# A change to a kernel

A Trainium2 kernel in Tile for eight cores. Each change is traced through the code before it is run; then its result is given, and at the end why.

## The inputs

From the reference program:

~~~python
D_MODEL = 1024
BATCH = 1
SEQ = 256
DEPTH = 2
N_MIXERS = 2
N_EVEN_LAYERS = (DEPTH + 1) // 2
N_ODD_LAYERS = DEPTH // 2
MLSTM_HEADS = 4
MLSTM_DV = D_MODEL // MLSTM_HEADS
MLSTM_DQK = MLSTM_DV // 2
MLSTM_QK_WIDTH = 2 * MLSTM_HEADS * MLSTM_DQK
MLSTM_V_WIDTH = MLSTM_HEADS * MLSTM_DV
MLSTM_PROJ = MLSTM_QK_WIDTH + 2 * MLSTM_V_WIDTH + 2 * MLSTM_HEADS
MLSTM_CHUNK = 64
CONV_WIDTH = 4
FGATE_BIAS_LO = 3.0
FGATE_BIAS_HI = 6.0
DIFF_HEADS = 8
DIFF_HEAD_DIM = D_MODEL // (2 * DIFF_HEADS)
DIFF_V_DIM = 2 * DIFF_HEAD_DIM
DIFF_QK_WIDTH = 2 * DIFF_HEADS * DIFF_HEAD_DIM
DIFF_PROJ = 2 * DIFF_QK_WIDTH + DIFF_HEADS * DIFF_V_DIM
Q_BLOCK = 128
NUM_BUCKETS = 32
REL_MAX_DISTANCE = 128
D_FF = 3584
N_EXPERTS = 8
TOP_K = 2
MOE_BLOCK = 256
NORM_EPS = 1e-6
SUBLN_EPS = 1e-5
kernel_name = 'mlstm_diffattn_moe_hybrid'
~~~

The reference program's inputs, by name, type and shape, before any split over the cores:

~~~text
x: bfloat16 [1, 256, 1024]
rel_bias_table: bfloat16 [32, 16]
mlstm_norm: bfloat16 [1, 1024]
mlstm_w_in: bfloat16 [1, 1024, 3080]
mlstm_conv_w: bfloat16 [1, 4, 1024]
mlstm_conv_b: bfloat16 [1, 1024]
mlstm_b_igate: bfloat16 [1, 4]
mlstm_b_fgate: bfloat16 [1, 4]
mlstm_head_norm: bfloat16 [1, 1024]
mlstm_w_out: bfloat16 [1, 1024, 1024]
diff_norm: bfloat16 [1, 1024]
diff_w_in: bfloat16 [1, 1024, 3072]
diff_lambda_q1: bfloat16 [1, 64]
diff_lambda_k1: bfloat16 [1, 64]
diff_lambda_q2: bfloat16 [1, 64]
diff_lambda_k2: bfloat16 [1, 64]
diff_subln: bfloat16 [1, 128]
diff_w_out: bfloat16 [1, 1024, 1024]
ffn_norm: bfloat16 [1, 1024]
ffn_w_gate: bfloat16 [1, 1024, 3584]
ffn_w_up: bfloat16 [1, 1024, 3584]
ffn_w_down: bfloat16 [1, 3584, 1024]
moe_norm: bfloat16 [1, 1024]
moe_w_router: bfloat16 [1, 1024, 8]
moe_b_router: bfloat16 [1, 8]
moe_w_gate: bfloat16 [1, 8, 1024, 3584]
moe_w_up: bfloat16 [1, 8, 1024, 3584]
moe_w_down: bfloat16 [1, 8, 3584, 1024]
final_norm: bfloat16 [1024]
~~~

## The kernel

This version passes the check below. Parts that the changes do not touch are left out, as marked.

~~~python
import math
import numpy as np
import concourse.bass as bass
from concourse import mybir
from concourse.dve_ops import TENSOR_MUL_SAT
F16 = mybir.dt.float16
BF = mybir.dt.bfloat16
F32 = mybir.dt.float32
I32 = mybir.dt.int32
ALU = mybir.AluOpType
ACT = mybir.ActivationFunctionType
AX = mybir.AxisListType
DBG = None
RING = 15
WARM = (14, 6, 24)
C8 = ("core_a", "core_b", "hbm")
C4 = ("core_b", "hbm")
G8 = [list(range(8))]
LAM_INIT = 0.8 - 0.6 * math.exp(-0.3)
def input_shard_spec():
    return {
        "mlstm_head_norm": (None, C8),
# ... lines 23 to 32 left out
def _bucket_onehot():
    n = np.arange(256)
    nf = np.maximum(n, 1).astype(np.float32)
    large = 16 + (np.log(nf / np.float32(16)) / np.float32(math.log(8.0)) * 16).astype(np.int32)
    large = np.minimum(large, 31)
    b = np.where(n < 16, n, large)
    oh = np.zeros((32, 512), np.float32)
    for j in range(256):
        oh[b[255 - j], j] = 1.0
    return oh
def kernel(tc, ins, outs):
    nc = tc.nc
    V, S, T, P, SY = nc.vector, nc.scalar, nc.tensor, nc.gpsimd, nc.sync
    from contextlib import ExitStack
    ctx = ExitStack()
    with ctx:
# ... lines 49 to 54 left out
        def tl(name, shape, dt):
            return sb.tile(shape, dt, name=name, tag=name)
        def tw(name, shape, dt, bufs=1, tag=None):
            return pool[0].tile(shape, dt, name=name, tag=tag or name, bufs=bufs)
        def pt(shape, dt=F32):
            n = int(np.prod(shape[1:]))
            t = ps[0].tile([128, 512 if dt == F32 else 1024], dt, name="b1", tag="b1")
            v = t[0:shape[0], 0:n]
            if len(shape) == 3:
                v = v.rearrange("p (a b) -> p a b", a=shape[1])
            return v
        def ring():
            return rp.tile([128, 4096], BF, name="w", tag="w")
        def v3(t, a, b, k, p=128):
            return t[0:p, a:b].rearrange("p (k n) -> p k n", k=k)
        def dbg(name, ap):
            if DBG is not None:
                DBG(name, ap)
        pid = SY.partition_id()
        hd = pid // 2
        vpar = V.partition_id() % 2
        cf = np.zeros((128, 256), np.float32)
# ... lines 77 to 86 left out
        ET = mybir.EngineType
# ... lines 88 to 91 left out
        xt = tw("xt", [128, 2, 1024], BF)
        xv = ins["x"][0].rearrange("(t p) d -> p t d", p=128)
        SY.dma_start(out=xt[:, 0, :], in_=xv[:, 0, :])
        S.dma_start(out=xt[:, 1, :], in_=xv[:, 1, :])
        chh = tl("chh", [128, 896], F16)
        S.dma_start(out=chh[:, 0:128], in_=ch_dram[:, 0:128])
        idh, idrh, su, iot = (chh[:, a:b] for a, b in ((0, 128), (128, 256), (256, 384), (384, 896)))
        ct = tw("ct", [128, 256], F32)
        prow = [tl("prow%d" % i, [32 + 32 * i, 128], BF) for i in range(2)]
        pc = [tl("pc%d" % i, [128, 32 + 32 * i], F32) for i in range(2)]
        for t in prow:
            V.memset(t[:], 0.0)
        nprow = [0, 0]
        PC = {}
        def addrow(eng, i, key, ap, n):
            a = nprow[i]
            eng.dma_start(out=prow[i][a:a + n, :], in_=ap)
            PC[key] = i, a
            nprow[i] += n
        addrow(S, 0, "mlstm_norm", ins["mlstm_norm"][0].rearrange("(r p) -> r p", p=128), 8)
        addrow(S, 0, "head_norm", ins["mlstm_head_norm"][0:1, :], 1)
        ppid = P.partition_id()
        phd = ppid // 2
        w_in = ins["mlstm_w_in"][0].rearrange("(k p) n -> p k n", p=128)
        wg = tl("wg", [128, 8, 5], BF)
        SY.dma_start(out=wg[:], in_=w_in[:, :, bass.ds(hd + 3072, 5)])
        gb = tl("gb", [128, 2], BF)
        P.dma_start(out=gb[:, 0:1], in_=ins["mlstm_b_igate"][0:1, bass.ds(phd, 1)].to_broadcast([128, 1]))
        P.dma_start(out=gb[:, 1:2], in_=ins["mlstm_b_fgate"][0:1, bass.ds(phd, 1)].to_broadcast([128, 1]))
        P.dma_start(out=ct[:], in_=cf_dram[:, :])
        P.dma_start(out=chh[:, 128:896], in_=ch_dram[:, 128:896])
        for k in ("ffn_norm", "diff_norm", "moe_norm"):
            addrow(P, 1, k, ins[k][0].rearrange("(r p) -> r p", p=128), 8)
        addrow(P, 1, "final_norm", ins["final_norm"][:].rearrange("(r p) -> r p", p=128), 8)
        addrow(P, 1, "subln", ins["diff_subln"][0:1, :], 1)
        wA = ring()
        wB = ring()
        wq, wk, wo = (v3(wA, i * 1024, (i + 1) * 1024, 8) for i in range(3))
        wout1 = wA[:, 3072:4096]
        wv = v3(wB, 0, 2048, 8)
        SY.dma_start(out=wq, in_=w_in[:, :, bass.ds(hd * 128, 128)])
        cwv = ins["mlstm_conv_w"][0].rearrange("j (s n) -> j s n", s=2)
        addrow(SY, 0, "cwq", cwv[:, 0, bass.ds(hd * 128, 128)], 4)
        addrow(SY, 0, "cwk", cwv[:, 1, bass.ds(hd * 128, 128)], 4)
        addrow(SY, 0, "cbq", ins["mlstm_conv_b"][0:1, bass.ds(hd * 128, 128)], 1)
        addrow(SY, 0, "cbk", ins["mlstm_conv_b"][0:1, bass.ds(hd * 128 + 512, 128)], 1)
        SY.dma_start(out=wk, in_=w_in[:, :, bass.ds(hd * 128 + 512, 128)])
        SY.dma_start(out=wo, in_=w_in[:, :, bass.ds(pid * 128 + 2048, 128)])
        SY.dma_start(out=wv, in_=w_in[:, :, bass.ds(hd * 256 + 1024, 256)])
        xo = tw("xo", [32, 1024], BF)
        SY.dma_start(out=xo[:], in_=ins["x"][0, bass.ds(pid * 32, 32), :])
        SY.dma_start(out=wout1, in_=ins["mlstm_w_out"][0])
        fg, fu = (v3(ring(), 0, 3584, 8) for _ in range(2))
        fd = v3(ring(), 0, 4096, 4, 112)
        SY.dma_start(out=fg, in_=ins["ffn_w_gate"][0].rearrange("(k p) n -> p k n", p=128))
        SY.dma_start(out=fu, in_=ins["ffn_w_up"][0].rearrange("(k p) n -> p k n", p=128))
        SY.dma_start(out=fd, in_=ins["ffn_w_down"][0].rearrange("(k p) n -> p k n", p=112))
        tab = tl("tab", [32, 2], BF)
        P.dma_start(out=tab[:], in_=ins["rel_bias_table"][:, :])
        oh = tl("oh", [32, 512], F16)
        P.dma_start(out=oh[:], in_=oh_dram[:, :])
        lamv = tl("lamv", [128, 4, 64], BF)
        for i, k in enumerate(("diff_lambda_q1", "diff_lambda_k1", "diff_lambda_q2", "diff_lambda_k2")):
            P.dma_start(out=lamv[:, i, :], in_=ins[k][0:1, :].to_broadcast([128, 64]))
        wD = ring()
        dw = wD[:, 0:3072].rearrange("p (k i n) -> p k i n", k=8, i=3)
        d_in = ins["diff_w_in"][0].rearrange("(k p) n -> p k n", p=128)
        wout2 = wD[:, 3072:4096]
        wr = tl("wr", [128, 8, 8], BF)
        eo = ppid // 4 * 4
        ex = 4 - eo
        wrv = ins["moe_w_router"][0].rearrange("(k p) n -> p k n", p=128)
        br = tl("br", [128, 8], BF)
        for i, o in enumerate((eo, ex)):
            P.dma_start(out=wr[:, :, i * 4:(i + 1) * 4], in_=wrv[:, :, bass.ds(o, 4)])
            P.dma_start(out=br[:, i * 4:(i + 1) * 4], in_=ins["moe_b_router"][0:1, bass.ds(o, 4)].to_broadcast([128, 4]))
        dep = mybir.DependencyInfo(mybir.DependencyClass.Sync, mybir.DependencyReason.DATA)
        def after(d, gate):
            if gate is not None:
                tc.add_manual_dep(d.ins, gate.ins.name, dep, reason="stream")
        def load_dw(gate):
            for i in range(3):
                after(SY.dma_start(out=dw[:, :, i, :], in_=d_in[:, :, bass.ds(pid * 128 + i * 1024, 128)]), gate)
        def load_wout2(gate):
            after(SY.dma_start(out=wout2, in_=ins["diff_w_out"][0]), gate)
        chunks = [None] * 24
        nxt = [0]
        def load_half(gate):
# ... lines 180 to 185 left out
            if j < 4:
                w = ins["moe_w_up" if j % 2 else "moe_w_gate"][0, e].rearrange("(k p) n -> p k n", p=128)
                fs = slice(0, 512) if j < 2 else slice(512, 896)
                d = SY.dma_start(out=chunks[i][:, h * 4:h * 4 + 4, :], in_=w[:, h * 4:h * 4 + 4, fs])
            else:
                w = ins["moe_w_down"][0, e].rearrange("(k p) n -> p k n", p=128)
                m = 5 if e == 3 else 4
                ks = slice(m, 7) if h else slice(0, m)
                d = SY.dma_start(out=chunks[i][:, ks, :], in_=w[:, ks, (j - 4) * 512:(j - 3) * 512])
            after(d, gate)
        def loads(n, gate=None):
            for _ in range(min(n, 48 - nxt[0])):
                load_half(gate)
        loads(2)
        ones_b = tl("ones_b", [128, 128], BF)
        V.memset(ones_b[:], 1.0)
        ones_h = tl("ones_h", [128, 128], F16)
        V.memset(ones_h[:], 1.0)
        ones_f = tl("ones_f", [128, 256], F32)
        V.memset(ones_f[:], 1.0)
        EPS = [1e-6, 1e-5, 1e-18]
        epst = tl("epst", [128, 3], F32)
        for i, v in enumerate(EPS):
            V.memset(epst[:, i:i + 1], v)
        mneg = ct[:, 0:128]
        def warm(n):
            w_ = pt([128, 256])
            for _ in range(n):
                T.matmul(w_, ones_b[:], wz[:], start=True, stop=True)
        wz = tl("wz", [128, 256], BF)
        V.memset(wz[:], 0.0)
        warm(34)
        ss = tw("ss", [128, 2], F32)
        junk = tw("junk", [128, 1024], F16)
        S.activation(junk[:], xt[:, 0, :], ACT.Square, accum_out=ss[:, 0:1])
        junk2 = tw("junk2", [128, 1024], F16)
        V.tensor_tensor_reduce(out=junk2[:], in0=xt[:, 1, :], in1=xt[:, 1, :], op0=ALU.mult, op1=ALU.add, scale=1.0, scalar=0.0, accum_out=ss[:, 1:2])
        idb = tl("idb", [128, 128], BF)
        V.tensor_copy(idb[:], idh)
        def col(key, i=0):
            t, a = PC[key]
            return pc[t][:, a + i:a + i + 1]
        def cols(key, n=8):
            t, a = PC[key]
            return pc[t][:, a:a + n]
        def params(i):
            n = 32 + 32 * i
            pp = pt([128, n], BF)
            T.transpose(pp, prow[i][:], idb[0:n, 0:n])
            V.tensor_copy(pc[i][:], pp)
        def rsqrt(out, tmp, in_, scale, eps):
            S.activation(tmp, in_, ACT.Ln, bias=epsc(eps), scale=scale)
            return S.activation(out, tmp, ACT.Exp, scale=-0.5)
        def epsc(eps):
            return epst[:, EPS.index(eps):EPS.index(eps) + 1]
        ms = tw("ms", [128, 2], F32)
        rs1 = tw("rs1", [128, 2], F32)
        rsqrt(rs1[:], ms[:], ss[:], 1.0 / 1024, 1e-6)
        xs = tw("xs", [128, 2, 1024], F16)
        h1 = tw("h1", [128, 8, 256], F16)
        for t in range(2):
            V.tensor_scalar(xs[:, t, :], xt[:, t, :], rs1[:, t:t + 1], None, ALU.mult)
        params(0)
        for k0, n, act in ((0, 3, 0), (3, 3, 1), (6, 2, 0)):
            tp = pt([128, 4, 256], F16)
            for k in range(n):
                for t in range(2):
                    T.transpose(tp[:, k, t * 128:(t + 1) * 128], xs[:, t, (k0 + k) * 128:(k0 + k + 1) * 128], idh)
            for k in range(n):
                kk = k0 + k
                if act:
                    S.activation(h1[:, kk, :], tp[:, k, :], ACT.Copy, scale=col("mlstm_norm", kk))
                else:
                    V.tensor_scalar(h1[:, kk, :], tp[:, k, :], col("mlstm_norm", kk), None, ALU.mult)
        dbg("h1", h1[:])
        def mm8(out, lhs, rhs):
            for k in range(8):
                m = T.matmul(out, lhs(k), rhs(k), start=(k == 0), stop=(k == 7))
                first = m if k == 0 else first
            return first
        dgs = {}
        def mkdg(nm):
            dg = tw("dg" + nm, [128, 4, 128], F16)
            for j in range(4):
                V.tensor_scalar(dg[:, j, :], idh, col("cw" + nm, j), None, ALU.mult)
            dgs[nm] = dg
        xps = {}
        for nm in "qk":
            xps[nm] = tw("xp" + nm, [128, 260], F16)
            V.memset(xps[nm][:, 0:4], 0.0)
        mkdg("q")
        gi = pt([128, 256])
        gf = pt([128, 256])
        mm8(gf[:], lambda k: wg[:, k, 4:5].to_broadcast([128, 128]), lambda k: h1[:, k, :])
        mm8(gi[:], lambda k: wg[:, k, 0:1].to_broadcast([128, 128]), lambda k: h1[:, k, :])
        gbf = tw("gbf", [128, 2], F32)
        V.tensor_copy(gbf[:], gb[:])
# ... lines 283 to 296 left out
        MM = tw("MM", [128, 256], F32)
# ... lines 298 to 341 left out
        for t in range(2):
            vp = pt([128, 256])
            mm8(vp, lambda k: h1[:, k, t * 128:(t + 1) * 128], lambda k: wv[:, k, :])
            if t:
                S.activation(vv[:, t, :], vp, ACT.Copy)
            else:
                V.tensor_copy(vv[:, t, :], vp)
        SD0 = tw("SD0", [128, 256], F16)
        SD1 = tw("SD1", [128, 128], F16)
        KS = 128 ** -0.5
# ... lines 352 to 354 left out
        num = pt([128, 2, 256])
        def apply(dst, lhs):
            T.matmul(dst[:, 0:128], lhs(0), SD0[:, 0:128], start=True, stop=True)
            T.matmul(dst[:, 128:256], lhs(0), SD0[:, 128:256], start=True, stop=False)
            T.matmul(dst[:, 128:256], lhs(1), SD1[:], start=False, stop=True)
        apply(den[:], lambda t: ones_h[:])
        for hf in range(2):
            apply(num[:, hf, :], lambda t: vv[:, t, hf * 128:(hf + 1) * 128])
        sq = tw("sq", [128, 2, 256], BF)
        S.activation(sq[:], num[:], ACT.Square)
        ssp = pt([128, 256])
        for hf in range(2):
            T.matmul(ssp[:], ones_b[:], sq[:, hf, :], start=(hf == 0), stop=(hf == 1))
        xr = tl("xr", [128, 8, 32], F32)
        tp = pt([128, 8, 32], BF)
        for k in range(8):
            T.transpose(tp[:, k, :], xo[:, k * 128:(k + 1) * 128], idb[0:32, 0:32])
        dd = tw("dd", [128, 256], F32)
        V.scalar_tensor_tensor(dd[:], den[:], -1.0, flo[:], ALU.mult, ALU.max)
        V.tensor_tensor(dd[:], den[:], dd[:], ALU.max)
        V.scalar_tensor_tensor(dd[:], dd[:], 1e-6, dd[:], ALU.mult, ALU.mult)
        V.scalar_tensor_tensor(dd[:], ssp[:], 1.0 / 256, dd[:], ALU.mult, ALU.add)
        rr = tw("rr", [128, 256], F32)
        S.activation(dd[:], dd[:], ACT.Ln, bias=epsc(1e-18))
        V.scalar_tensor_tensor(dd[:], dd[:], -0.5, lo[:], ALU.mult, ALU.subtract)
        S.activation(rr[:], dd[:], ACT.Exp)
        g16 = tl("g16", [128, 256], F16)
        V.scalar_tensor_tensor(g16[:].unsqueeze(1), num[:, bass.ds(vpar, 1), :], col("head_norm"), rr[:].unsqueeze(1), ALU.mult, ALU.mult)
        V.tensor_copy(xr[:], tp[:])
        dbg("g16", g16[:])
        pre.__exit__(None, None, None)
        pre = tc.sbuf_pool(name="pre2", bufs=1, reuse_waits="tile")
        pool[0] = pre.__enter__()
        def alltoall_sum(emit, xin, xout, table=False, mid=None, nload=lambda g: loads(2, g)):
            rcv = [tw("rcv%d" % h, [128, 8, 128], F16) for h in range(2)]
            with tc.collective(replica_groups=G8, shared_outs=[r[:] for r in rcv], sems=2) as cc:
                for h in range(2):
                    src = tw("snd%d" % h, [128, 8, 4, 32], F16)
                    for b in range(2):
                        bank = pt([128, 2, 256])
                        for i in range(2):
                            emit(h * 4 + b * 2 + i, bank[:, i, :])
                        o_ = src[:, :, b * 2:b * 2 + 2, :].rearrange("p s t k -> p t s k")
                        i_ = bank.rearrange("p t (s k) -> p t s k", s=8)
                        if h == 0:
                            V.tensor_copy(o_, i_)
                        else:
                            last = S.activation(o_, i_, ACT.Copy)
                    cc.remote_dma_broadcast_einops(rcv[h][:], src[:].rearrange("p s t k -> p s (t k)"),
                                                   remote_sem=cc.sems[h], rearrange="R p S f -> S p R f")
                nload(last)
                if mid:
                    mid()
                warm(WARM[0])
                if table:
                    S.preload_act_table_set("natural_log_exp_and_others")
                for h in range(2):
                    cc.wait_inc(cc.sems[h], 16, acquire=[rcv[h][:]])
            for h in range(2):
                acc = pt([128, 4, 32])
                for r in range(8):
                    T.matmul(acc.rearrange("p t k -> p (t k)"), idh, rcv[h][:, r, :], start=(r == 0), stop=(r == 7))
                V.tensor_tensor(xout[:, h * 4:h * 4 + 4, :], acc, xin[:, h * 4:h * 4 + 4, :], ALU.add)
        def norm_T(x, wkey, dt=F16, eps=1e-6, then=()):
            sp = pt([128, 32])
            sq = tw("nsq", [128, 8, 32], BF)
            for h in range(2):
                S.activation(sq[:, h * 4:h * 4 + 4, :], x[:, h * 4:h * 4 + 4, :], ACT.Square)
            warm(WARM[1])
            for k in range(8):
                T.matmul(sp, ones_b[:], sq[:, k, :], start=(k == 0), stop=(k == 7))
            xw = tw("nxw", [128, 8, 32], F32)
            V.tensor_tensor(xw[:], x[:], cols(wkey).unsqueeze(2).to_broadcast([128, 8, 32]), ALU.mult)
            m_ = tw("nm", [128, 32], F32)
            r_ = tw("nr", [128, 32], F32)
            rsqrt(r_[:], m_[:], sp, 1.0 / 1024, eps)
            warm(WARM[2])
            h_ = tw("nh", [128, 8, 32], dt)
            g = V.tensor_tensor(h_[:], xw[:], r_[:].unsqueeze(1).to_broadcast([128, 8, 32]), ALU.mult)
            for f in then:
                f(g)
            return h_
        def gather(h_, ev):
            with tc.collective(replica_groups=G8, shared_outs=[ev[:]], sems=1) as cc:
                inc = cc.remote_dma_broadcast_einops(ev[:], h_[:], remote_sem=cc.sems[0], repeat="R p t k -> S p t R k")
                cc.wait_inc(cc.sems[0], inc, acquire=[ev[:]])
            return lambda k, a=0, b=8: ev[:, k, a:b, :].rearrange("p r k -> p (r k)")
        idb2 = tl("idb2", [128, 128], BF)
        bdr = nc.dram_tensor("bias_rev", [2, 512], BF)
        nlam = tl("nlam", [128, 1], F32)
        bt0 = tl("bt0", [128, 2, 128], BF)
        bt1 = tl("bt1", [128, 2, 256], BF)
        bap = bdr[:, :]
        def mid1():
            params(1)
            V.tensor_copy(idb2[:], idrh)
            bp = pt([2, 512])
# ... lines 452 to 462 left out
            V.scalar_tensor_tensor(nlam[:], lams[:, 1:2], -LAM_INIT, lams[:, 0:1], ALU.add, ALU.subtract)
        def toeplitz(g):
            for m in range(2):
                S.dma_start(out=bt0[:, m, :], in_=bass.AP(bap.tensor, m * 512 + 128, [[1, 128], [1, 128]]))
                S.dma_start(out=bt1[:, m, :], in_=bass.AP(bap.tensor, m * 512, [[1, 128], [1, 256]]))
        x1 = tl("x1", [128, 8, 32], F32)
        alltoall_sum(lambda d, o: T.matmul(o, wout1[:, d * 128:(d + 1) * 128], g16[:], start=True, stop=True), xr, x1, nload=load_dw, mid=mid1)
        dbg("x1", x1[:])
        h2 = gather(norm_T(x1, "ffn_norm", then=(load_wout2, lambda g: loads(8, g), toeplitz)), tw("ev", [128, 8, 8, 32], F16, bufs=2))
        S.preload_act_table_set("silu_and_others")
        ffn_first = []
        act = tw("act", [112, 4, 256], F16)
        for j in range(2):
            gp = pt([112, 2, 256])
            up = pt([112, 2, 256])
            for jj in range(2):
                f0 = (j * 2 + jj) * 112
                ffn_first.append(mm8(gp[:, jj, :], lambda k: fg[:, k, f0:f0 + 112], h2))
            for jj in range(2):
                f0 = (j * 2 + jj) * 112
                mm8(up[:, jj, :], lambda k: fu[:, k, f0:f0 + 112], h2)
            th = tw("fth%d" % j, [112, 2, 256], F32)
            S.activation(th[:], gp, ACT.Silu)
            V.tensor_tensor(act[:, j * 2:j * 2 + 2, :], up, th[:], ALU.mult)
        x2 = tl("x2", [128, 8, 32], F32)
        def down(d, o):
            for j in range(4):
                T.matmul(o, fd[:, j, d * 128:(d + 1) * 128], act[:, j, :], start=(j == 0), stop=(j == 3))
        alltoall_sum(down, x1, x2, table=True)
        dbg("x2", x2[:])
        h3 = gather(norm_T(x2, "diff_norm", then=(lambda g: loads(8, g),)), tw("ev", [128, 8, 8, 32], F16, bufs=2))
        qT = tw("qT", [128, 256], F16)
        kT = tw("kT", [128, 256], F16)
        v2 = tw("v2", [128, 2, 128], F16)
        p1 = pt([128, 256])
        mm8(p1[:], lambda k: dw[:, k, 0, :], h3)
        S.activation(qT[:], p1[:], ACT.Copy, scale=0.125)
        p2 = pt([128, 256])
        mm8(p2[:], lambda k: dw[:, k, 1, :], h3)
        V.tensor_copy(kT[:], p2[:])
        vps = []
        def vproj(t):
            p3 = pt([128, 128])
            mm8(p3[:], lambda k: h3(k, t * 4, t * 4 + 4), lambda k: dw[:, k, 2, :])
            vps.append(p3)
        vproj(0)
        sm = tw("sm", [128, 4], F32)
        mx = tw("mx", [128, 4], F32)
        lps = []
        for t in (1, 0):
            K = 128 * (t + 1)
            for m in range(2):
                lp = pt([128, 256])
                T.matmul(lp[:, 0:K], idb2[:], (bt1 if t else bt0)[:, m, :], start=True, stop=False)
                T.matmul(lp[:, 0:K], qT[m * 64:(m + 1) * 64, t * 128:(t + 1) * 128], kT[m * 64:(m + 1) * 64, 0:K], start=False, stop=True)
                lps.append((t, m, K, lp))
        vproj(1)
        warm(12)
        for t, m, K, lp in lps:
            i = t * 2 + m
            V.tensor_reduce(mx[:, i:i + 1], lp[:, 0:K], AX.X, ALU.max, negate=True)
        Es = {}
        for t, m, K, lp in lps:
            i = t * 2 + m
            E = tw("E%d%d" % (t, m), [128, 256], F32)
            S.activation(E[:, 0:K], lp[:, 0:K], ACT.Exp, bias=mx[:, i:i + 1], accum_out=sm[:, i:i + 1])
            Es[t, m] = E
            if m == 1:
                S.activation(v2[:, t, :], vps[t], ACT.Copy)
        oT = pt([128, 256])
        rc = tw("rc", [128, 4], F32)
        As = {}
        for t in (1, 0):
            K = 128 * (t + 1)
            V.reciprocal(rc[:, 2 * t:2 * t + 2], sm[:, 2 * t:2 * t + 2])
            V.tensor_tensor(rc[:, 2 * t + 1:2 * t + 2], rc[:, 2 * t + 1:2 * t + 2], nlam[:], ALU.mult)
            A = tw("A%d" % t, [128, 256], F16)
# ... lines 540 to 542 left out
            for kb in range(t + 1):
                T.transpose(ap_[:, kb, :], A[:, kb * 128:(kb + 1) * 128], idh)
            As[t] = ap_
        for t in (1, 0):
            AT = tw("ATs%d" % t, [128, 2, 128], F16)
            if t:
                S.activation(AT[:, 0:t + 1, :], As[t][:, 0:t + 1, :], ACT.Copy)
            else:
                V.tensor_copy(AT[:, 0:t + 1, :], As[t][:, 0:t + 1, :])
            for kb in range(t + 1):
# ... lines 553 to 556 left out
        T.matmul(osp[:], ones_b[:], osq[:], start=True, stop=True)
        warm(13)
        om = tw("om", [128, 256], F32)
        orr = tw("orr", [128, 256], F32)
# ... lines 561 to 563 left out
        o16 = tw("o16", [128, 256], F16)
        V.scalar_tensor_tensor(o16[:], oT[:], sbl[:, 0:1], orr[:], ALU.mult, ALU.mult)
        dbg("o16", o16[:])
        x3 = tl("x3", [128, 8, 32], F32)
        alltoall_sum(lambda d, o: T.matmul(o, wout2[:, d * 128:(d + 1) * 128], o16[:], start=True, stop=True), x2, x3)
        dbg("x3", x3[:])
        h4 = gather(norm_T(x3, "moe_norm", then=(lambda g: loads(48, g),)), tl("ev4", [128, 8, 8, 32], F16))
        pre.__exit__(None, None, None)
        moe = tc.sbuf_pool(name="moe", bufs=1, reuse_waits="tile")
        pool[0] = moe.__enter__()
        S.preload_act_table_set("silu_and_others")
        yT = [tw("yT%d" % i, [128, 8, 256], F16) for i in range(2)]
        ypk = [tw("ypk%d" % h, [128, 4, 768], F16) for h in range(2)]
        for i in range(2):
            P.memset(yT[i][:], 0.0)
            P.memset(ypk[i][:, :, 256:512], 0.0)
        brf = tw("brf", [128, 8], F32)
        V.tensor_copy(brf[:], br[:])
        lp = pt([128, 2, 8])
        for t in range(2):
            mm8(lp[:, t, :], lambda k: h4(k, t * 4, t * 4 + 4), lambda k: wr[:, k, :])
        h4t = tw("h4t", [128, 2, 1024], F16)
        htp = []
        for t in range(2):
            tp = pt([128, 1024], F16)
            for k in range(8):
                T.transpose(tp[:, k * 128:(k + 1) * 128], h4(k, t * 4, t * 4 + 4), idh)
            htp.append(tp)
        lg = tw("lg", [128, 2, 8], F32)
        V.tensor_tensor(lg[:], lp, brf[:].unsqueeze(1).to_broadcast([128, 2, 8]), ALU.add)
        m8 = tw("m8", [128, 2, 8], F32)
        for t in range(2):
            V.max(m8[:, t, :], lg[:, t, :])
        Mh = tw("Mh", [128, 2, 4], F16)
        V.tensor_tensor(Mh[:], lg[:, :, 0:4], m8[:, :, 1:2].to_broadcast([128, 2, 4]), ALU.is_ge)
        rk = pt([128, 3, 4])
        T.matmul(rk[:, 2, :], ones_h[:], Mh[:, 0, :], start=True, stop=False)
        T.matmul(rk[:, 2, :], ones_h[:], Mh[:, 1, :], start=False, stop=True)
        T.matmul(rk[:, 0, :], su, Mh[:, 0, :], start=True, stop=True)
        T.matmul(rk[:, 1, :], ones_h[:], Mh[:, 0, :], start=True, stop=False)
        T.matmul(rk[:, 1, :], su, Mh[:, 1, :], start=False, stop=True)
        cnt = tw("cnt", [1, 9], I32)
        V.tensor_scalar(cnt[:, 0:4], rk[0:1, 2, :], 1.0, None, ALU.max)
        r1 = tw("r1", [128, 2, 4], F32)
        V.scalar_tensor_tensor(r1[:], rk[:, 0:2, :], 1.0, Mh[:], ALU.add, ALU.mult)
        shp = {}
        def regs(e, engines):
            for E, nm in engines:
                n = E.value_load(cnt[0:1, e:e + 1], min_val=1, max_val=256)
                shp[nm, e] = E.shape_register(e)
                E.move_shape([shp[nm, e]], [[(1, n)]])
                if nm != "T":
                    shp[nm + "2", e] = E.shape_register(e + 4)
                    E.move_shape([shp[nm + "2", e]], [[(1, n), (256, 2)]])
        def copy2(e, b, out, in_):
            if b % 2:
                R = shp["S2", e]
                S.activation(out.shape_from_register(R), in_.shape_from_register(R), ACT.Copy)
            else:
                R = shp["V2", e]
                V.tensor_copy(out.shape_from_register(R), in_.shape_from_register(R))
        def onehot(e):
            Pe = tw("Pe", [128, 2, 256], BF, bufs=2)
            for t in range(2):
                V.tensor_scalar(Pe[:, t, :], iot[:, 0:256], r1[:, t, e:e + 1], None, ALU.is_equal)
            return Pe
        def gather_e(e, Pe):
            xe = tw("xe", [128, 8, 256], BF, bufs=2)
            for b in range(4):
                g = pt([128, 2, 256])
                for i in range(2):
                    d = b * 2 + i
                    for t in range(2):
                        T.matmul(g[:, i, :].shape_from_register(shp["T", e]), h4t[:, t, d * 128:(d + 1) * 128],
                                 Pe[:, t, :].shape_from_register(shp["T", e]), start=(t == 0), stop=(t == 1))
                copy2(e, b, xe[:, b * 2:b * 2 + 2, :], g)
            return xe
        warm(10)
        regs(0, ((T, "T"),))
        Pe = onehot(0)
        V.tensor_copy(h4t[:, 0, :], htp[0])
        S.activation(h4t[:, 1, :], htp[1], ACT.Copy)
        regs(0, ((V, "V"), (S, "S")))
        xe = gather_e(0, Pe)
        PQ = tw("PQ", [128, 2, 512], F16)
        Q = tw("Q", [128, 4, 256], BF)
        off = tw("off", [128, 4], F32)
        gh = tw("gh", [128, 2, 2], BF)
# ... lines 652 to 658 left out
        def later(f, *a, **k):
            todo.append(lambda: f(*a, **k))
        def slots():
            cnf = tw("cnf", [128, 4], F32)
# ... lines 663 to 668 left out
            z = tw("z", [128, 2, 4], F32)
            later(V.scalar_tensor_tensor, z[:], s2[:].to_broadcast([128, 2, 4]), -0.5, lg[:, :, 0:4], ALU.mult, ALU.add)
            sid = tw("sid", [128, 2, 3], F32)
            later(V.tensor_tensor, sid[:], Mh[:, :, 0:3], off[:, 0:3].unsqueeze(1).to_broadcast([128, 2, 3]), ALU.mult)
# ... lines 673 to 679 left out
            G = tw("G", [128, 2, 4], F32)
# ... lines 681 to 698 left out
        def scatter_mat():
            qp = pt([128, 4, 256], F16)
            for sl in range(4):
                for t in range(2):
                    T.transpose(qp[:, sl, t * 128:(t + 1) * 128], PQ[:, t, sl * 128:(sl + 1) * 128], idh)
            S.activation(Q[:], qp, ACT.Copy)
        def scatter_last(Pe):
            qp = pt([128, 2, 256], BF)
            for u in range(2):
                for t in range(2):
                    T.transpose(qp[:, u, t * 128:(t + 1) * 128], Pe[:, t, u * 128:(u + 1) * 128], idb[:])
            gp = pt([128, 2, 2])
            for u in range(2):
                for t in range(2):
                    T.matmul(gp[:, u, :], Pe[:, t, u * 128:(u + 1) * 128], gh[:, t, :], start=(t == 0), stop=(t == 1))
            S.activation(Q3[:], qp, ACT.Copy)
            V.tensor_reduce(g3[:].unsqueeze(2), gp, AX.X, ALU.add)
        def down_proj(e, acts):
            o = V.value_load(cnt[0:1, 4 + e:5 + e], min_val=0, max_val=512) if e else 0
            for h in range(2):
                down_half(e, acts, h, o)
        def down_half(e, acts, h, o):
            y_ = yT[e % 2]
            for b in (h * 2, h * 2 + 1):
                g = pt([128, 2, 256])
                for i in range(2):
                    d = b * 2 + i
                    w = chunks[e * 6 + 4 + d // 4]
                    for f in range(7):
                        T.matmul(g[:, i, :].shape_from_register(shp["T", e]), w[:, f, (d % 4) * 128:(d % 4 + 1) * 128],
                                 acts[f][:].shape_from_register(shp["T", e]), start=(f == 0), stop=(f == 6))
                copy2(e, b, y_[:, b * 2:b * 2 + 2, :], g)
            V.tensor_copy(ypk[h][:, :, bass.ds(o, 256) if e else slice(0, 256)], y_[:, h * 4:h * 4 + 4, :])
# ... lines 732 to 734 left out
        def slot_major(p):
            tp = pt([128, 1024], F16)
            for sl in range(4):
                for i in range(2):
                    T.transpose(tp[:, (sl * 2 + i) * 128:(sl * 2 + i + 1) * 128], ypk[p // 2][:, (p % 2) * 2 + i, sl * 128:(sl + 1) * 128], idh)
            o = ysl[p].rearrange("p s i d -> p (s i d)")
            if p % 2:
                S.activation(o, tp, ACT.Copy)
            else:
                V.tensor_copy(o, tp)
        psl = []
        def early():
            pps.__exit__(None, None, None)
            for nm in ("psa", "psb"):
                c = tc.psum_pool(name=nm, bufs=4, reuse_waits="tile")
                psl.append(c)
                ps[0] = c.__enter__()
# ... lines 752 to 757 left out
            R = T.shape_register(2)
# ... lines 759 to 774 left out
        for e in range(4):
            R, RS, RV = shp["T", e], shp["S", e], shp["V", e]
# ... lines 777 to 804 left out
        dls = []
        def down_last(h, f0, f1):
            w = chunks[22 + h]
            if f0 == 0:
# ... lines 809 to 820 left out
        with tc.collective(replica_groups=G8, shared_outs=[r[:] for r in rcv], sems=2) as cc:
# ... lines 822 to 841 left out
            for h in range(2):
                cc.wait_inc(cc.sems[h], 16, acquire=[rcv[h][:]])
        for h in range(2):
            acc = pt([128, 4, 32])
# ... lines 846 to 849 left out
        moe.__exit__(None, None, None)
        moe = tc.sbuf_pool(name="fin", bufs=1, reuse_waits="tile")
        pool[0] = moe.__enter__()
        sq = tw("fsq", [128, 8, 32], BF)
        xw = tw("fxw", [128, 8, 32], F16)
# ... lines 855 to 875 left out
        with tc.collective(replica_groups=G8, shared_outs=[e[:] for e in evs], sems=2) as cc:
            for h in range(2):
                cc.remote_dma_broadcast_einops(evs[h][:], fos[h][:], remote_sem=cc.sems[h], repeat="R p f -> S p R f")
            for h in range(2):
                cc.wait_inc(cc.sems[h], 16, acquire=[evs[h][:]])
                SY.dma_start(out=ov[:, :, h * 512:(h + 1) * 512], in_=evs[h][:])
        man.__exit__(None, None, None)
# ... lines 883 to 886 left out
~~~

## The check

Each version is built for the chip and then run in the instruction-level simulator with its race detector on. The run must end, and the outputs must be finite and agree with the reference within bounds. A version can fail by a data race, a semaphore race, a deadlock, NaN or inf, wrong values, a read of memory that it has not written, or a refusal by the build. The simulator fills memory that was never written with NaN and refuses most reads of bytes that still belong to an earlier tile. Tile gives a tile its slot at its first write; tiles of one tag take their slots in the order in which the code first writes them, while other ready work may be reordered; a deadlock over slots is found when the kernel is built.

## Change 1, to the kernel above

~~~diff
--- before.py
+++ after.py
@@ -97,11 +97,12 @@
         S.dma_start(out=chh[:, 0:128], in_=ch_dram[:, 0:128])
         idh, idrh, su, iot = (chh[:, a:b] for a, b in ((0, 128), (128, 256), (256, 384), (384, 896)))
         ct = tw("ct", [128, 256], F32)
-        prow = [tl("prow%d" % i, [32 + 32 * i, 128], BF) for i in range(2)]
-        pc = [tl("pc%d" % i, [128, 32 + 32 * i], F32) for i in range(2)]
+        NP = (32, 64, 32)
+        prow = [tl("prow%d" % i, [n, 128], BF) for i, n in enumerate(NP)]
+        pc = [tl("pc%d" % i, [128, n], F32) for i, n in enumerate(NP)]
         for t in prow:
             V.memset(t[:], 0.0)
-        nprow = [0, 0]
+        nprow = [0, 0, 0]
         PC = {}
         def addrow(eng, i, key, ap, n):
             a = nprow[i]
@@ -118,6 +119,11 @@
         gb = tl("gb", [128, 2], BF)
         P.dma_start(out=gb[:, 0:1], in_=ins["mlstm_b_igate"][0:1, bass.ds(phd, 1)].to_broadcast([128, 1]))
         P.dma_start(out=gb[:, 1:2], in_=ins["mlstm_b_fgate"][0:1, bass.ds(phd, 1)].to_broadcast([128, 1]))
+        cwv = ins["mlstm_conv_w"][0].rearrange("j (s n) -> j s n", s=2)
+        addrow(P, 2, "cwq", cwv[:, 0, bass.ds(phd * 128, 128)], 4)
+        addrow(P, 2, "cwk", cwv[:, 1, bass.ds(phd * 128, 128)], 4)
+        addrow(P, 2, "cbq", ins["mlstm_conv_b"][0:1, bass.ds(phd * 128, 128)], 1)
+        addrow(P, 2, "cbk", ins["mlstm_conv_b"][0:1, bass.ds(phd * 128 + 512, 128)], 1)
         P.dma_start(out=ct[:], in_=cf_dram[:, :])
         P.dma_start(out=chh[:, 128:896], in_=ch_dram[:, 128:896])
         for k in ("ffn_norm", "diff_norm", "moe_norm"):
@@ -130,22 +136,19 @@
         wout1 = wA[:, 3072:4096]
         wv = v3(wB, 0, 2048, 8)
         SY.dma_start(out=wq, in_=w_in[:, :, bass.ds(hd * 128, 128)])
-        cwv = ins["mlstm_conv_w"][0].rearrange("j (s n) -> j s n", s=2)
-        addrow(SY, 0, "cwq", cwv[:, 0, bass.ds(hd * 128, 128)], 4)
-        addrow(SY, 0, "cwk", cwv[:, 1, bass.ds(hd * 128, 128)], 4)
-        addrow(SY, 0, "cbq", ins["mlstm_conv_b"][0:1, bass.ds(hd * 128, 128)], 1)
-        addrow(SY, 0, "cbk", ins["mlstm_conv_b"][0:1, bass.ds(hd * 128 + 512, 128)], 1)
         SY.dma_start(out=wk, in_=w_in[:, :, bass.ds(hd * 128 + 512, 128)])
         SY.dma_start(out=wo, in_=w_in[:, :, bass.ds(pid * 128 + 2048, 128)])
         SY.dma_start(out=wv, in_=w_in[:, :, bass.ds(hd * 256 + 1024, 256)])
         xo = tw("xo", [32, 1024], BF)
         SY.dma_start(out=xo[:], in_=ins["x"][0, bass.ds(pid * 32, 32), :])
         SY.dma_start(out=wout1, in_=ins["mlstm_w_out"][0])
-        fg, fu = (v3(ring(), 0, 3584, 8) for _ in range(2))
-        fd = v3(ring(), 0, 4096, 4, 112)
-        SY.dma_start(out=fg, in_=ins["ffn_w_gate"][0].rearrange("(k p) n -> p k n", p=128))
-        SY.dma_start(out=fu, in_=ins["ffn_w_up"][0].rearrange("(k p) n -> p k n", p=128))
-        SY.dma_start(out=fd, in_=ins["ffn_w_down"][0].rearrange("(k p) n -> p k n", p=112))
+        fgu = [v3(ring(), 0, 3584, 4) for _ in range(2)]
+        fd = v3(ring(), 0, 4096, 4)
+        for h in range(2):
+            for i, k in enumerate(("ffn_w_gate", "ffn_w_up")):
+                SY.dma_start(out=fgu[h][:, :, i * 448:i * 448 + 448], in_=ins[k][0].rearrange("(k p) n -> p k n", p=128)[:, h * 4:h * 4 + 4, :])
+        SY.dma_start(out=fd[:, 0:3, :], in_=ins["ffn_w_down"][0, 0:384, :].rearrange("(k p) n -> p k n", p=128))
+        SY.dma_start(out=fd[64:128, 3, :], in_=ins["ffn_w_down"][0, 384:448, :])
         tab = tl("tab", [32, 2], BF)
         P.dma_start(out=tab[:], in_=ins["rel_bias_table"][:, :])
         oh = tl("oh", [32, 512], F16)
@@ -214,7 +217,7 @@
                 T.matmul(w_, ones_b[:], wz[:], start=True, stop=True)
         wz = tl("wz", [128, 256], BF)
         V.memset(wz[:], 0.0)
-        warm(34)
+        warm(39)
         ss = tw("ss", [128, 2], F32)
         junk = tw("junk", [128, 1024], F16)
         S.activation(junk[:], xt[:, 0, :], ACT.Square, accum_out=ss[:, 0:1])
@@ -229,7 +232,7 @@
             t, a = PC[key]
             return pc[t][:, a:a + n]
         def params(i):
-            n = 32 + 32 * i
+            n = NP[i]
             pp = pt([128, n], BF)
             T.transpose(pp, prow[i][:], idb[0:n, 0:n])
             V.tensor_copy(pc[i][:], pp)
@@ -248,8 +251,8 @@
         params(0)
         for k0, n, act in ((0, 3, 0), (3, 3, 1), (6, 2, 0)):
             tp = pt([128, 4, 256], F16)
-            for k in range(n):
-                for t in range(2):
+            for t in range(2):
+                for k in range(n):
                     T.transpose(tp[:, k, t * 128:(t + 1) * 128], xs[:, t, (k0 + k) * 128:(k0 + k + 1) * 128], idh)
             for k in range(n):
                 kk = k0 + k
@@ -269,6 +272,7 @@
             for j in range(4):
                 V.tensor_scalar(dg[:, j, :], idh, col("cw" + nm, j), None, ALU.mult)
             dgs[nm] = dg
+        params(2)
         xps = {}
         for nm in "qk":
             xps[nm] = tw("xp" + nm, [128, 260], F16)
@@ -396,7 +400,7 @@
                             emit(h * 4 + b * 2 + i, bank[:, i, :])
                         o_ = src[:, :, b * 2:b * 2 + 2, :].rearrange("p s t k -> p t s k")
                         i_ = bank.rearrange("p t (s k) -> p t s k", s=8)
-                        if h == 0:
+                        if b == 0:
                             V.tensor_copy(o_, i_)
                         else:
                             last = S.activation(o_, i_, ACT.Copy)
@@ -429,16 +433,19 @@
             r_ = tw("nr", [128, 32], F32)
             rsqrt(r_[:], m_[:], sp, 1.0 / 1024, eps)
             warm(WARM[2])
-            h_ = tw("nh", [128, 8, 32], dt)
-            g = V.tensor_tensor(h_[:], xw[:], r_[:].unsqueeze(1).to_broadcast([128, 8, 32]), ALU.mult)
+            h_ = [tw("nh%d" % h, [128, 4, 32], dt) for h in range(2)]
+            for h in range(2):
+                g = V.tensor_tensor(h_[h][:], xw[:, h * 4:h * 4 + 4, :], r_[:].unsqueeze(1).to_broadcast([128, 4, 32]), ALU.mult)
             for f in then:
                 f(g)
             return h_
         def gather(h_, ev):
-            with tc.collective(replica_groups=G8, shared_outs=[ev[:]], sems=1) as cc:
-                inc = cc.remote_dma_broadcast_einops(ev[:], h_[:], remote_sem=cc.sems[0], repeat="R p t k -> S p t R k")
-                cc.wait_inc(cc.sems[0], inc, acquire=[ev[:]])
-            return lambda k, a=0, b=8: ev[:, k, a:b, :].rearrange("p r k -> p (r k)")
+            with tc.collective(replica_groups=G8, shared_outs=[e[:] for e in ev], sems=2) as cc:
+                for h in range(2):
+                    cc.remote_dma_broadcast_einops(ev[h][:], h_[h][:], remote_sem=cc.sems[h], repeat="R p t k -> S p t R k")
+                for h in range(2):
+                    cc.wait_inc(cc.sems[h], 16, acquire=[ev[h][:]])
+            return lambda k, a=0, b=8: ev[k // 4][:, k % 4, a:b, :].rearrange("p r k -> p (r k)")
         idb2 = tl("idb2", [128, 128], BF)
         bdr = nc.dram_tensor("bias_rev", [2, 512], BF)
         nlam = tl("nlam", [128, 1], F32)
@@ -468,44 +475,61 @@
         x1 = tl("x1", [128, 8, 32], F32)
         alltoall_sum(lambda d, o: T.matmul(o, wout1[:, d * 128:(d + 1) * 128], g16[:], start=True, stop=True), xr, x1, nload=load_dw, mid=mid1)
         dbg("x1", x1[:])
-        h2 = gather(norm_T(x1, "ffn_norm", then=(load_wout2, lambda g: loads(8, g), toeplitz)), tw("ev", [128, 8, 8, 32], F16, bufs=2))
+        h2 = gather(norm_T(x1, "ffn_norm", then=(load_wout2, lambda g: loads(8, g), toeplitz)), [tw("ev%d" % h, [128, 4, 8, 32], F16, bufs=2) for h in range(2)])
         S.preload_act_table_set("silu_and_others")
-        ffn_first = []
-        act = tw("act", [112, 4, 256], F16)
-        for j in range(2):
-            gp = pt([112, 2, 256])
-            up = pt([112, 2, 256])
-            for jj in range(2):
-                f0 = (j * 2 + jj) * 112
-                ffn_first.append(mm8(gp[:, jj, :], lambda k: fg[:, k, f0:f0 + 112], h2))
-            for jj in range(2):
-                f0 = (j * 2 + jj) * 112
-                mm8(up[:, jj, :], lambda k: fu[:, k, f0:f0 + 112], h2)
-            th = tw("fth%d" % j, [112, 2, 256], F32)
-            S.activation(th[:], gp, ACT.Silu)
-            V.tensor_tensor(act[:, j * 2:j * 2 + 2, :], up, th[:], ALU.mult)
+        act = tw("act", [128, 4, 256], F16)
+        th = [tw("fth%d" % i, [128, 2, 256], F32) for i in range(2)]
+        fb = [pt([128, 2, 256]) for _ in range(4)]
+        def ffn_lhs(b, i, k):
+            w = fgu[k // 4][:, k % 4, :]
+            if (b, i) == (1, 1):
+                return w.rearrange("p (a n) -> p a n", a=2)[:, :, 384:448]
+            c = (0, 256, 448, 704)[b] + i * 128
+            return w[:, c:c + 128]
+        for kh in range(2):
+            for b in range(4):
+                n = 1 if b == 3 else 2
+                for i in range(n):
+                    for k in range(kh * 4, kh * 4 + 4):
+                        T.matmul(fb[b][:, i, :], ffn_lhs(b, i, k), h2(k), start=(k == 0 and i == 0), stop=(k == 7 and i == n - 1))
+                if kh == 0:
+                    continue
+                if b == 0:
+                    S.activation(th[0][:], fb[0], ACT.Silu)
+                elif b == 1:
+                    S.activation(th[1][:, 0, :], fb[1][:, 0, :], ACT.Silu)
+                    S.activation(th[1][64:128, 1, :], fb[1][0:64, 1, :], ACT.Silu)
+                    V.tensor_tensor(act[64:128, 3, :], fb[1][64:128, 1, :], th[1][64:128, 1, :], ALU.mult)
+                elif b == 2:
+                    V.tensor_tensor(act[:, 0:2, :], fb[2], th[0][:], ALU.mult)
+                else:
+                    V.tensor_tensor(act[:, 2, :], fb[3][:, 0, :], th[1][:, 0, :], ALU.mult)
         x2 = tl("x2", [128, 8, 32], F32)
         def down(d, o):
-            for j in range(4):
-                T.matmul(o, fd[:, j, d * 128:(d + 1) * 128], act[:, j, :], start=(j == 0), stop=(j == 3))
+            for n, (j, a) in enumerate(((3, 64), (0, 0), (1, 0), (2, 0))):
+                T.matmul(o, fd[a:128, j, d * 128:(d + 1) * 128], act[a:128, j, :], start=(n == 0), stop=(n == 3))
         alltoall_sum(down, x1, x2, table=True)
         dbg("x2", x2[:])
-        h3 = gather(norm_T(x2, "diff_norm", then=(lambda g: loads(8, g),)), tw("ev", [128, 8, 8, 32], F16, bufs=2))
+        h3 = gather(norm_T(x2, "diff_norm", then=(lambda g: loads(8, g),)), [tw("ev%d" % h, [128, 4, 8, 32], F16, bufs=2) for h in range(2)])
         qT = tw("qT", [128, 256], F16)
         kT = tw("kT", [128, 256], F16)
         v2 = tw("v2", [128, 2, 128], F16)
         p1 = pt([128, 256])
-        mm8(p1[:], lambda k: dw[:, k, 0, :], h3)
+        p2 = pt([128, 256])
+        vps = [pt([128, 128]) for _ in range(2)]
+        def half(out, kh, lhs, rhs):
+            for k in range(kh * 4, kh * 4 + 4):
+                T.matmul(out, lhs(k), rhs(k), start=(k == 0), stop=(k == 7))
+        def vproj(t, kh):
+            half(vps[t], kh, lambda k: h3(k, t * 4, t * 4 + 4), lambda k: dw[:, k, 2, :])
+        for kh in range(2):
+            half(p1, kh, lambda k: dw[:, k, 0, :], h3)
+            half(p2, kh, lambda k: dw[:, k, 1, :], h3)
+            vproj(0, kh)
+            if kh == 0:
+                vproj(1, kh)
         S.activation(qT[:], p1[:], ACT.Copy, scale=0.125)
-        p2 = pt([128, 256])
-        mm8(p2[:], lambda k: dw[:, k, 1, :], h3)
         V.tensor_copy(kT[:], p2[:])
-        vps = []
-        def vproj(t):
-            p3 = pt([128, 128])
-            mm8(p3[:], lambda k: h3(k, t * 4, t * 4 + 4), lambda k: dw[:, k, 2, :])
-            vps.append(p3)
-        vproj(0)
         sm = tw("sm", [128, 4], F32)
         mx = tw("mx", [128, 4], F32)
         lps = []
@@ -516,7 +540,7 @@
                 T.matmul(lp[:, 0:K], idb2[:], (bt1 if t else bt0)[:, m, :], start=True, stop=False)
                 T.matmul(lp[:, 0:K], qT[m * 64:(m + 1) * 64, t * 128:(t + 1) * 128], kT[m * 64:(m + 1) * 64, 0:K], start=False, stop=True)
                 lps.append((t, m, K, lp))
-        vproj(1)
+        vproj(1, 1)
         warm(12)
         for t, m, K, lp in lps:
             i = t * 2 + m
@@ -567,7 +591,7 @@
         x3 = tl("x3", [128, 8, 32], F32)
         alltoall_sum(lambda d, o: T.matmul(o, wout2[:, d * 128:(d + 1) * 128], o16[:], start=True, stop=True), x2, x3)
         dbg("x3", x3[:])
-        h4 = gather(norm_T(x3, "moe_norm", then=(lambda g: loads(48, g),)), tl("ev4", [128, 8, 8, 32], F16))
+        h4 = gather(norm_T(x3, "moe_norm", then=(lambda g: loads(48, g),)), [tl("ev4%d" % h, [128, 4, 8, 32], F16) for h in range(2)])
         pre.__exit__(None, None, None)
         moe = tc.sbuf_pool(name="moe", bufs=1, reuse_waits="tile")
         pool[0] = moe.__enter__()
@@ -580,15 +604,28 @@
         brf = tw("brf", [128, 8], F32)
         V.tensor_copy(brf[:], br[:])
         lp = pt([128, 2, 8])
+        h4t = tw("h4t", [128, 2, 1024], F16)
+        htp = [[pt([128, 512], F16) for _ in range(2)] for _ in range(2)]
+        def logits(kh):
+            for t in range(2):
+                for k in range(kh * 4, kh * 4 + 4):
+                    T.matmul(lp[:, t, :], h4(k, t * 4, t * 4 + 4), wr[:, k, :], start=(k == 0 and t == 0), stop=(k == 7 and t == 1))
+        def tok_major(kh, t):
+            for k in range(4):
+                T.transpose(htp[kh][t][:, k * 128:(k + 1) * 128], h4(kh * 4 + k, t * 4, t * 4 + 4), idh)
+        def tok_copy(eng, kh, t):
+            o = h4t[:, t, kh * 512:kh * 512 + 512]
+            if eng is S:
+                S.activation(o, htp[kh][t], ACT.Copy)
+            else:
+                V.tensor_copy(o, htp[kh][t])
+        logits(0)
         for t in range(2):
-            mm8(lp[:, t, :], lambda k: h4(k, t * 4, t * 4 + 4), lambda k: wr[:, k, :])
-        h4t = tw("h4t", [128, 2, 1024], F16)
-        htp = []
-        for t in range(2):
-            tp = pt([128, 1024], F16)
-            for k in range(8):
-                T.transpose(tp[:, k * 128:(k + 1) * 128], h4(k, t * 4, t * 4 + 4), idh)
-            htp.append(tp)
+            tok_major(0, t)
+            tok_copy(S, 0, t)
+        logits(1)
+        tok_major(1, 0)
+        tok_copy(S, 1, 0)
         lg = tw("lg", [128, 2, 8], F32)
         V.tensor_tensor(lg[:], lp, brf[:].unsqueeze(1).to_broadcast([128, 2, 8]), ALU.add)
         m8 = tw("m8", [128, 2, 8], F32)
@@ -602,6 +639,7 @@
         T.matmul(rk[:, 0, :], su, Mh[:, 0, :], start=True, stop=True)
         T.matmul(rk[:, 1, :], ones_h[:], Mh[:, 0, :], start=True, stop=False)
         T.matmul(rk[:, 1, :], su, Mh[:, 1, :], start=False, stop=True)
+        tok_major(1, 1)
         cnt = tw("cnt", [1, 9], I32)
         V.tensor_scalar(cnt[:, 0:4], rk[0:1, 2, :], 1.0, None, ALU.max)
         r1 = tw("r1", [128, 2, 4], F32)
@@ -641,8 +679,7 @@
         warm(10)
         regs(0, ((T, "T"),))
         Pe = onehot(0)
-        V.tensor_copy(h4t[:, 0, :], htp[0])
-        S.activation(h4t[:, 1, :], htp[1], ACT.Copy)
+        tok_copy(V, 1, 1)
         regs(0, ((V, "V"), (S, "S")))
         xe = gather_e(0, Pe)
         PQ = tw("PQ", [128, 2, 512], F16)
~~~

### Trace

1. The hunks in order.
   - A third parameter tile `prow2`/`pc2` (`NP = (32, 64, 32)`). The conv `addrow` calls move from `SY`, index 0, to `P`, index 2.
   - `fg, fu, fd` become `fgu[0..1]` of [128,4,896] and `fd` of [128,4,1024].
   - `warm(39)`; `params` uses `NP`; the h1 transpose loops swap; `params(2)` is added.
   - The send copies in `alltoall_sum` split by `b`.
   - `norm_T` returns two tiles, tags `nh0`/`nh1`; `gather` uses two outputs and two semaphores, tags `ev0`/`ev1` and `ev40`/`ev41`.
   - The FFN is split over kh in four banks `fb`, and `down` is reordered with a K=64 step.
   - The diff projections are split over kh.
   - MoE logits, `htp` and the `h4t` copies are split.

2. Parameter rows. Rows in `prow[0]`: 8+1 = 9. Rows in `prow[2]`: 4+4+1+1 = 10, within 32. `prow[1]` gets 8·4+1 = 33, within 64. `phd` is assigned before the moved calls, and `cwv` is created just above its first use. `V.memset(t[:], 0.0)` runs over all three tiles, so the [32,128] transpose reads written bytes. Is `pc[2]` written before `col("cwq", j)`? `params(2)` stands before `mkdg("q")`, and `idb` is already copied. `PC[key]` carries index 2, so `col` picks the right tile. The growth is 256+128 bytes per partition, too small for a sum.

3. `params(2)` in PSUM: its transpose waits for the P-queue loads, and its copy on V follows copies of earlier banks. Those depend only on earlier transposes, so no slot cycle arises.

4. Swapped h1 loops: the same slices `tp[:, k, t*128...]` are written before the reads; `tp[:, 3, :]` stays unwritten and unread for n=3. The longer warm-up writes only its own bank.

5. Weight loads. `fgu[h][:, :, i*448:i*448+448]` is [128,4,448] and its source slice has the same shape. The four DMAs cover columns 0..895 of both tiles. Ring tiles stay three, so the ring slot count is unchanged. `fd[:, 0:3, :]` holds rows 0..383, and `fd[64:128, 3, :]` holds rows 384..447. `fd[0:64, 3, :]` is unwritten; step 10 checks its readers.

6. Send copies. For each h, b=0 goes to V and b=1 to S, writing disjoint t ranges of `src`; both precede the broadcast that reads all of `src`. `last` is set at h=0, b=1 and finally at h=1, b=1, so `nload(last)` has a value and gates on the last copy.

7. Gather. Each half of `h_` is [128,4,32], and the receiver [128,4,8,32]. Is 16 the right count when the old code used the returned `inc`? The unchanged final gather, with the same 8-core group, a `repeat` broadcast and one semaphore per half, waits for 16; `alltoall_sum` does too. Each half has its own semaphore, so one half's arrivals cannot meet the other's wait; both waits acquire their own tile. Index check: k=5 gives `ev[1][:, 1, a:b, :]`, flattened to 256 columns; k=3 gives `ev[0][:, 3]`. Reuse: `ev0` and `ev1` keep `bufs=2`, so h2 and h3 use different slots.

8. FFN accumulation in PSUM. Does i=1 lose its clear? For b=0, kh=0: i=0, k=0 has start and clears the whole bank's bits; k=1..3 add. Then i=1, k=0 has no start, finds columns 256..511 clear and overwrites. The Trainium skill (PSUM) names just this idiom: first_mm only on the first matmul in the bank, groups on disjoint columns. At kh=1, k=4..7 add to both halves with no second start. Other banks' starts clear only themselves. The order holds, since PE matmuls complete in program order. For b=3, n=1, only columns 0..255 are written, and only `fb[3][:, 0, :]` is read.

9. FFN columns. Gate is 0..447, up 448..895. b=0: gate 0..255. b=1, i=0: gate 256..383; i=1: `[:, :, 384:448]` of two groups of 448 gives gate 384..447 on output partitions 0..63 and up 384..447 on 64..127. That operand is [128,2,64], 128 columns, its partition from dim 0 and later steps inside the row. b=2: up 0..255. b=3: column 704, up 256..383. All 448 of each are covered once.

10. FFN elementwise. `S.activation(th[1][64:128, 1, :], fb[1][0:64, 1, :], ACT.Silu)` moves gate to partitions 64..127, with starts on quadrant boundaries. The multiply then reads `fb[1][64:128, 1, :]` and `th[1][64:128, 1, :]`: one PSUM input, one SBUF input, both starting at 64. S and V on the `fb[1]` bank are ordered by same-bank tracking. `act[:, 0:2]`, `act[:, 2]` and `act[64:128, 3]` get features 0..255, 256..383, 384..447, matching `fd`. In `down`, a=64 with j=3 reads only partitions 64..127 of `fd` and `act`, so no unwritten byte is read. The other j values read 0..127, all written.

11. Row tiles in `down`. Do K=64 at row 64 and K=128 collide in a bank? The full-height matmul occupies rows 64..127 also, so the two are not separate row tiles running side by side. The K=64 start writes M=128 and thus clears all four quadrants; three K=128 steps then add. The next d writes its own columns after that sum is finished, so its clear harms nothing.

12. Diff projections. `p1`, `p2`, `vps[0]`, `vps[1]` are four banks, first written at kh=0 in that order. The four `lp` make eight; assuming the tag has the eight physical banks (the pool line is left out), is the ninth, from `warm(12)`, stuck? `p1` and `p2` are released by the qT and kT copies, on which the `lp` matmuls already depend; no cycle. `vproj(1, 1)` adds k=4..7 to a bank nothing else has started in, and precedes the v2 copies. `vps[t]` indices match.

13. MoE logits. `logits(0)` starts at t=0, k=0 only; t=1, k=0 overwrites clear columns 8..15. `logits(1)` adds. The transposes in between use other banks, so their clearing does not touch `lp`. `htp` takes four tiles of 512 F16 written columns.

14. MoE slots. First-write order is lp, htp00, htp01, htp10, rk, htp11, warm: seven, several released by S early. `rk` precedes htp11 although its `pt` call is later, and slots are given at first write. No earlier writer waits on htp11.

15. `h4t`: four copies fill (t, half) = (0,0), (1,0), (0,1), (1,1); `tok_copy(V, 1, 1)` comes before `gather_e(0, Pe)`. The removed `htp` copies are all replaced.

16. Among the names dropped: `ffn_first`, `fg`, `fu`. No printed line after the change uses them; omitted lines cannot be checked.

17. Weighing. No step ended in a fault. The riskiest new access is the startless i=1 group in `fb`, closed by `start=(k == 0 and i == 0)` clearing the whole bank first. Next is the two-dimensional stationary slice in b=1, whose shape gives exactly 128 columns; a builder objection to it is the remaining doubt. The forecast is a pass.

Verdict before the run: it passes the check (chance of passing: 84 in 100).

### Result

The version was refused by the build.

~~~text
AssertionError: matmul: the stationary operand (lhsT) lowers to [[4096, 128], [448, 2], [1, 64]], which must be a [K, M] pattern with exactly one free dimension (got 3 dims including the partition dim); slice or rearrange lhsT so its free dims merge (the compiler back end: "RHS AP can only have one free dimension")
~~~

## Trying a fix

The message refuses a stationary operand: partition dim [4096, 128], then two free dims, [448, 2] and [1, 64], where one is allowed. 4096 is the ring tile's row. The other two are `w.rearrange("p (a n) -> p a n", a=2)[:, :, 384:448]` in `ffn_lhs`: gate columns 384..447 and, 448 further on, up columns 384..447. Step 17 of the trace left a builder objection here as a doubt. The new return line sets it off, over a layout with gate at 0..447 and up at 448..895. A repair must put both 64-column pieces side by side, so that one run of 128 columns keeps their output partitions. Reordering up at load does this; splitting the matmul would need separate clears per partition half. The other printed stationary slices merge into one run.

~~~diff
--- before.py
+++ after.py
@@ -146,6 +146,6 @@
         fd = v3(ring(), 0, 4096, 4)
         for h in range(2):
-            for i, k in enumerate(("ffn_w_gate", "ffn_w_up")):
-                SY.dma_start(out=fgu[h][:, :, i * 448:i * 448 + 448], in_=ins[k][0].rearrange("(k p) n -> p k n", p=128)[:, h * 4:h * 4 + 4, :])
+            for k, c, a, n in (("ffn_w_gate", 0, 0, 448), ("ffn_w_up", 448, 384, 64), ("ffn_w_up", 512, 0, 384)):
+                SY.dma_start(out=fgu[h][:, :, c:c + n], in_=ins[k][0].rearrange("(k p) n -> p k n", p=128)[:, h * 4:h * 4 + 4, a:a + n])
         SY.dma_start(out=fd[:, 0:3, :], in_=ins["ffn_w_down"][0, 0:384, :].rearrange("(k p) n -> p k n", p=128))
         SY.dma_start(out=fd[64:128, 3, :], in_=ins["ffn_w_down"][0, 384:448, :])
@@ -483,7 +483,5 @@
         def ffn_lhs(b, i, k):
             w = fgu[k // 4][:, k % 4, :]
-            if (b, i) == (1, 1):
-                return w.rearrange("p (a n) -> p a n", a=2)[:, :, 384:448]
-            c = (0, 256, 448, 704)[b] + i * 128
+            c = b * 256 + i * 128
             return w[:, c:c + 128]
         for kh in range(2):
~~~

Columns now run gate 0..447, up 384..447 at 448, up 0..383 at 512. With `c = b * 256 + i * 128`, b=1, i=1 takes 384..511, one free dim, with gate on partitions 0..63 and up on 64..127 as before; b=2 and b=3 take up 0..383. The three loads per half cover 896 columns, and no space is added. The build stopped early, so a fault in the split gather or the partition-shifting activation may still be hidden; a pass is likelier. Chance of passing: 82 in 100.

The patched version passed the check.

The passing run confirms that the one-run operand builds and that the reordered columns give right values; the patched version was not run on a chip. The patch cures the fault and keeps the change, at the price of one more load per half. Before the run it was said that a repair "must put both 64-column pieces side by side" and that a split "would need separate clears per partition half". Both are false: the i=0 start writes 128 partitions and clears the whole bank, so two startless 64-column matmuls could also serve.

## Why change 1 failed

The rule comes from the build's message: lhsT must have exactly one free dimension, and a total of 128 columns does not satisfy it. Before the change each stationary operand of the gate and up projections was a single run of 112 columns, `fg[:, k, f0:f0 + 112]` or its `fu` twin, so gate and up were never joined in one operand.

On a chip. The build refuses this version, so no program exists and nothing reaches a chip.

The trace in hindsight. Step 9 let the fault pass, though what it states of the columns is true. On the new operand it closed on "128 columns, its partition from dim 0 and later steps inside the row". That tests the partition rule for access patterns, not what a stationary operand may look like. Step 17 named the same slice as "the remaining doubt" but ranked it below the startless PSUM group, and its weighing rested on the untested step 9. The patched version passed with that group unchanged.

Comparing `ffn_lhs` with the other printed `lhs` operands would have raised the question. They are single runs, one broadcast column, or slices such as `h3(k, t * 4, t * 4 + 4)`, whose two dims lie end to end and merge. Among the printed ones, the new operand alone had two runs with a gap between them.

To carry over. When a change gives a matmul a stationary operand with more than one free dimension, write out its [step, count] pairs and check that the free dimensions merge into one; a correct total of columns is not enough.
